# A change to a kernel

A Trainium2 kernel in raw Bass. Each change is traced through the code before it is run; then its result is given, and at the end why.

## The inputs

From the reference program:

~~~python
D_MODEL = 1024
BATCH = 1
SEQ = 128
DEPTH = 1
DEC_BATCH = 1
DEC_SEQ = 512
PAST_LEN = 128
GRID_W = 64
N_DIFF_HEADS = 4
DIFF_HEAD_DIM = 64
ATT_WIDTH = N_DIFF_HEADS * 2 * DIFF_HEAD_DIM
N_FOURIER_GROUPS = 4
FOURIER_GROUP_DIM = 128
FOURIER_WIDTH = N_FOURIER_GROUPS * FOURIER_GROUP_DIM
MIX_WIDTH = ATT_WIDTH + FOURIER_WIDTH
IN_WIDTH = 3 * ATT_WIDTH + FOURIER_WIDTH
ROPE_BASE = 10000.0
Q_BLOCK = 128
N_PEER_HEADS = 8
PEER_KEY_DIM = 256
N_KEYS = 128
N_EXPERTS = N_KEYS * N_KEYS
PEER_TOPK = 16
TOKEN_BLOCK = 128
EPS = 1e-6
kernel_name = "hybrid_diffattn_fnet_peer_dit_step"
_drawn_inputs = setup_inputs
def setup_inputs(seed: int = 0) -> dict:
    key = jax.random.key(seed)
    ks = jax.random.split(key, 24)
    f32 = jnp.float32
    nrm = lambda k, shp, sc: jax.random.normal(k, shp, f32) * sc
    D = D_MODEL
    cshape = (DEC_BATCH, DEPTH, PAST_LEN, N_DIFF_HEADS, 2 * DIFF_HEAD_DIM)
    return {
        "x_prompt": nrm(ks[0], (BATCH, SEQ, D), 1.0),
        "x_sample": nrm(ks[1], (DEC_BATCH, DEC_SEQ, D), 1.0),
        "cache_k": nrm(ks[2], cshape, 1.0),
        "cache_v": nrm(ks[3], cshape, 1.0),
        "c": nrm(ks[4], (DEC_BATCH, D), 1.0),
        "c_ctx": nrm(ks[5], (D,), 1.0),
        "w_mod": nrm(ks[6], (DEPTH, D, 6 * D), D ** -0.5),
        "b_mod": nrm(ks[7], (DEPTH, 6 * D), 0.01),
        "norm1_g": 1.0 + nrm(ks[8], (DEPTH, D), 0.05),
        "w_in": nrm(ks[9], (DEPTH, D, IN_WIDTH), D ** -0.5),
        "lam_q1": nrm(ks[10], (DEPTH, DIFF_HEAD_DIM), 0.1),
        "lam_k1": nrm(ks[11], (DEPTH, DIFF_HEAD_DIM), 0.1),
        "lam_q2": nrm(ks[12], (DEPTH, DIFF_HEAD_DIM), 0.1),
        "lam_k2": nrm(ks[13], (DEPTH, DIFF_HEAD_DIM), 0.1),
        "subln_g": 1.0 + nrm(ks[14], (DEPTH, 2 * DIFF_HEAD_DIM), 0.05),
        "w_fourier": nrm(ks[15], (DEPTH, N_FOURIER_GROUPS, FOURIER_GROUP_DIM, FOURIER_GROUP_DIM), FOURIER_GROUP_DIM ** -0.5),
        "w_out": nrm(ks[16], (DEPTH, MIX_WIDTH, D), MIX_WIDTH ** -0.5),
        "norm2_g": 1.0 + nrm(ks[17], (DEPTH, D), 0.05),
        "w_query": nrm(ks[18], (DEPTH, D, N_PEER_HEADS * PEER_KEY_DIM), D ** -0.5),
        "sub_keys": nrm(ks[19], (DEPTH, N_PEER_HEADS, 2, N_KEYS, PEER_KEY_DIM // 2), (PEER_KEY_DIM // 2) ** -0.5),
        "expert_u": nrm(ks[20], (DEPTH, N_EXPERTS, D), D ** -0.5),
        "expert_v": nrm(ks[21], (DEPTH, N_EXPERTS, D), 0.5),
        "final_g": 1.0 + nrm(ks[22], (D,), 0.05),
    }
def setup_inputs(seed=0):
    import zlib
    import numpy as np
    out = dict(_drawn_inputs(seed))
    spreads = {}
    factors = {'lam_q1': 5.712}
    for name, (base, spread) in spreads.items():
        noise = np.random.default_rng([zlib.crc32(name.encode()), seed]).standard_normal(out[name].shape)
        drawn = base * np.exp(spread * noise) if base else spread * noise
        out[name] = __import__('jax').numpy.asarray(drawn.astype(out[name].dtype))
    for name, factor in factors.items():
        out[name] = (out[name] * factor).astype(out[name].dtype)
    return out
~~~

## The kernel

This version passes the check below. Parts that the changes do not touch are left out, as marked.

~~~python
import math
from contextlib import ExitStack
import numpy as np
import concourse.bass as bass
from concourse import mybir
ds = bass.ds
P = 128
D = 1024
KD = D // P
NBLK = 5
NSMP = 4
H = 4
DH = 64
# ... lines 14 to 19 stand in the diff
PH = 8
TOPK = 16
NCAND = 80
NKEY = 128
SLOTS = PH * TOPK
LAM_INIT = 0.8 - 0.6 * math.exp(-0.3 * 0)
EPS = 1e-6
NEG = -3.0e38
WRING = 3
# ... lines 29 to 31 left out
PAIRS = NB1 // 2
SPARSE = (4, 0)
RPB = 4
RR = 8
SEG = NB1 // 4
ORDER = (1, 2, 3, 4, 0)
FIN = (4, 0, 1, 2, 3)
QUAD = 4
# ... lines 40 to 50 stand in the diff
                jobs.append((("headT", c, b - 1), "act"))
            if b == 0 and turned:
                jobs.append((("headT", turned, NBLK - 1), "act"))
    jobs += [(("fold", 0), "act"), (("fold", 1), "dve")]
    units = [(s, g) for s in range(2) for g in range(4)]
    for i, u in enumerate(units):
        jobs += [(("fcos",) + u, "act"), (("fsin",) + u, "dve")]
        if i:
            jobs.append((("fmix",) + units[i - 1], "act"))
    jobs.append((("fmix",) + units[-1], "act"))
    return jobs
def _phase2_jobs():
    jobs = []
    for b in range(NBLK):
        jobs += [(("merge", b, half), "dve") for half in range(2)]
    for b in range(NBLK):
        jobs += [(("h2T", b, half), "act") for half in range(2)]
    def query(b, g):
        return [(("query", b, g), "act"), (("score", b, g), "dve")]
    jobs += query(ORDER[0], 0) + query(ORDER[0], 1)
    for n, b in enumerate(ORDER):
        jobs += query(b, 2) + query(b, 3)
        if n + 1 < NBLK:
            jobs += query(ORDER[n + 1], 0) + query(ORDER[n + 1], 1)
    return jobs
class Banks:
    def __init__(self, jobs, nbanks):
        self.pos = {name: n for n, (name, _) in enumerate(jobs)}
        self.who = [w for _, w in jobs]
        self.nbanks = nbanks
        self.total = len(jobs)
# ... lines 82 to 85 left out
def program(nc, xall, condT, w_mod, b_mod, norm1_g, w_in, lam4, subln_g, w_fourier, w_out, norm2_g,
# ... lines 87 to 92 left out
    with ctx:
# ... lines 94 to 98 left out
        ones = sb("ones", [1, 32])
# ... lines 100 to 116 left out
        XO, G2O, MO, BO, WO, CO = 0, 5120, 7168, 13312, 18432, 35840
        ARENA = 51200
        with ExitStack() as over:
            def laid(name, shape, dt):
                return over.enter_context(nc.sbuf_tensor(name, shape, dt))
            HT_lo = laid("HT_lo", [P, KD, NBLK * P], f32r)
            over_gap = laid("over_gap", [P, BO - G2O], f32)
            HT_hi = laid("HT_hi", [P, KD, NBLK * P], f32r)
            w_lo = laid("w_lo", [P, WRING, KD, NC], f32r)
            w_hi = laid("w_hi", [P, KD, NC], f32r)
        arena = sb("arena", [P, WO])
        with nc.sbuf_tensor("arena_w", [P, ARENA - WO], f32) as arena_w:
            pass
        def cutout(lo, n, rows=slice(0, P)):
            return arena[rows, lo:lo + n] if lo < WO else arena_w[rows, lo - WO:lo - WO + n]
# ... lines 132 to 136 left out
        chunk = cutout(WO, WRING * KD * NC).rearrange("p (r k n) -> p r k n", r=WRING, k=KD)
        H1 = cutout(WO + WRING * KD * NC, 5120).rearrange("p (b d) -> p b d", b=NBLK)
        H2 = [cutout(BO, D)] + [cutout(WO + (MOD_CH + IN_CH) % WRING * KD * NC + b * D, D) for b in range(NSMP)]
        mixT = cutout(WO + WRING * KD * NC, 5120).rearrange("p (k t) -> p k t", k=KD)
        G2 = cutout(G2O, 2048).rearrange("p (c d) -> p c d", c=2)
        M = cutout(MO, 6144).rearrange("p (c w d) -> p c w d", c=2, w=3)
        SC2, SH2, G1 = range(3)
        h2T = cutout(MO, 5120).rearrange("p (k t) -> p k t", k=KD)
# ... lines 145 to 148 left out
        gbuf = cutout(WO, NKEY * P).rearrange("p (i t) -> p i t", i=NKEY)
        lhs1 = [cutout(lo + w * 512, 512).rearrange("p (t n) -> p t n", t=QUAD)
                for lo in (WO + 16384, MO + 5120) for w in range(2)]
# ... lines 152 to 180 left out
        gap = sb("gap", [P, CO - WO - 4096 - 2048 - 8 * TD - 2 * D])
        hT_hi, hT_lo = sb("hT_hi", [P, KD, TD], f32r), sb("hT_lo", [P, KD, TD], f32r)
        U_hi, U_lo = sb("U_hi", [P, 2, KD, P], f32r), sb("U_lo", [P, 2, KD, P], f32r)
        U_in = sb("U_in", [P, 2, KD, P])
        rows_mid = sb("rows_mid", [P, 2, D])
        rowr = ([cutout(BO + 1024 + r * D, D) for r in range(4)] + [rows_mid[:, r, :] for r in range(2)]
                + [rows_late[:, r, :] for r in range(2)])
        tmp2 = [U_in[:, 0].rearrange("p k n -> p (k n)"), U_in[:, 1].rearrange("p k n -> p (k n)"), V_in[:, 0]]
# ... lines 189 to 195 stand in the diff
        sig = creg[:, 14352:14368].rearrange("p (k c) -> p k c", k=KD)
        lamv = creg[:, 14368:14624].rearrange("p (w e) -> p w e", w=4)
        kT = creg[:, 0:3072].rearrange("p (h t) -> p h t", h=H)
        qT = creg[:, 3072:5632].rearrange("p (h t) -> p h t", h=H)
        V = creg[:, 5632:8704].rearrange("p (b n) -> p b n", b=6)
        WtT = creg[:, 8704:9984].rearrange("p (r s n) -> p r s n", r=2, s=5)
        ropet = creg[:, 9984:11008].rearrange("p (w n) -> p w n", w=2)
        heads = creg[:, 11008:12032].rearrange("p (r n) -> p r n", r=2)
        ropec = creg[:, 12032:12544].rearrange("p (w b e) -> p w b e", w=2, b=NSMP)
        ktc = creg[:, 13312:13824]
        F = creg[:, 9984:12544].rearrange("p (b n) -> p b n", b=NBLK)
        dftC = creg[:, 12544:12928].rearrange("p (m n) -> p m n", m=3)
        att = creg[:, 12544:13056]
        squares = creg[:, 9984:10496]
        fold = creg[:, 13824:14848].rearrange("p (m g n) -> p m g n", m=2, g=4)
        wf = creg[:, 14848:15360].rearrange("p (g n) -> p g n", g=4)
        x1_d = nc.dram_tensor("x1_scratch", (NBLK * P, D), f32, kind="Internal").ap()
        gates_d = nc.dram_tensor("gates_scratch", (NB1, P, TD), f32, kind="Internal").ap()
        h2_d = nc.dram_tensor("h2_scratch", (P, D), f32, kind="Internal").ap()
        ps = ctx.enter_context(nc.psum_tensor("ps", [P, 8, NC], f32))
        s_x = sem("s_x"); s_cond = sem("s_cond"); s_const = sem("s_const"); s_bmod = sem("s_bmod")
        s_gbc = sem("s_gbc"); s_kc = sem("s_kc"); s_vc = sem("s_vc"); s_rope = sem("s_rope")
        s_dft = sem("s_dft"); s_wq = sem("s_wq"); s_keys = sem("s_keys"); s_fing = sem("s_fing")
        s_chunk = [sem(f"s_chunk{i}") for i in range(WRING)]
# ... lines 220 to 225 left out
        s_rows = sem("s_rows"); s_bc = sem("s_bc")
        s_sq1 = sem("s_sq1"); s_var1 = sem("s_var1"); s_rstd1 = sem("s_rstd1"); s_h1 = sem("s_h1"); s_mod2 = sem("s_mod2")
        s_scores = sem("s_scores"); s_amax = sem("s_amax"); s_exp = sem("s_exp"); s_w = sem("s_w")
        s_wT = sem("s_wT"); s_wTc = sem("s_wTc"); s_pv = sem("s_pv"); s_praw = sem("s_praw"); s_asq = sem("s_asq"); s_avar = sem("s_avar")
# ... lines 230 to 238 left out
        s_uin = [sem(f"s_uin{i}") for i in range(2)]
        s_vin = [sem(f"s_vin{i}") for i in range(2)]
        s_gin = [sem(f"s_gin{i}") for i in range(2)]
        s_uhi = sem("s_uhi"); s_ulo = sem("s_ulo"); s_vhi = sem("s_vhi"); s_vlo = sem("s_vlo")
        s_a = sem("s_a"); s_ge = sem("s_ge"); s_c = sem("s_c"); s_chi = sem("s_chi"); s_clo = sem("s_clo")
        s_v = sem("s_v"); s_h2out = sem("s_h2out"); s_h2in = sem("s_h2in")
        s_row = [sem(f"s_row{i}") for i in range(RR)]
# ... lines 246 to 251 stand in the diff
        IN_ORDER = {"k": 0, "q": 1, "v": 2, "f": 3}
        IN_COL = {"q": 0, "k": 1, "v": 2, "f": 3}
        w_mod_v = w_mod.rearrange("(k p) n -> p k n", p=P)
        w_in_v = w_in.rearrange("(k p) n -> p k n", p=P)
        w_out_v = w_out.rearrange("(k p) n -> p k n", p=P)
        dftS = chunk[:, DFT_C % WRING].rearrange("p (m s) n -> p m s n", m=2)
        w_query_v = w_query.rearrange("(k p) n -> p k n", p=P)
        UNITS = [(b, h) for b in range(NBLK) for h in range(H)]
        block = ctx.enter_context(nc.Block())
        @block.sync
        def _(sp):
            for i in range(CHUNKS):
                if i == 1:
# ... lines 265 to 275 stand in the diff
                    c = i - OUT_C
                    src = w_out_v[:, :, c * NC:(c + 1) * NC]
                sp.dma_start(chunk[:, i % WRING], src).then_inc(s_chunk[i % WRING], 16)
                if i == DFT_C - 1:
                    sp.wait_ge(s_h1, NBLK)
                    sp.dma_start(dftC, dft_ch_d).then_inc(s_dft, 16)
                    sp.dma_start(wf, w_fourier).then_inc(s_dft, 16)
# ... lines 283 to 345 left out
            for n, b in enumerate(FIN):
# ... lines 347 to 350 left out
        def _(pool):
# ... lines 352 to 355 left out
            def spread_mod(j):
                pool.wait_ge(s_rows, j + 1)
                part, half = j // 2, j % 2
                for q in range(4):
                    c = q % 2
                    cols = slice(half * NC + q // 2 * HC, half * NC + (q // 2 + 1) * HC)
                    if part < 2:
                        dst = M1[:, c, 1 - part, cols]
                    else:
                        dst = G2[:, c, cols] if part == 5 else M[:, c, {2: G1, 3: SH2, 4: SC2}[part], cols]
                    pool.partition_broadcast(dst, rows[32 * q:32 * q + 1, j % 2, :], P).then_inc(s_bc, 1)
            for j in range(4):
                spread_mod(j)
            pool.wait_ge(s_bc, 16)
# ... lines 370 to 372 left out
            for j in range(4, MOD_CH):
                spread_mod(j)
            pool.wait_ge(s_bc, 4 * MOD_CH)
# ... lines 376 to 381 left out
            def stage_rows(k, i, g, count):
                at = (2 * i + g) * RR
                src = idx[:, k, at:at + RR] if isinstance(i, int) else idx[:, k, ds(at, RR)]
                pool.tensor_copy(idxn[:, g, :], src).then_inc(s_ix, 1)
# ... lines 386 to 408 left out
            for n, (table, k) in enumerate(((expert_u, 1), (expert_v, 0), (expert_v, 1))):
                with pool.Fori(0, SLOTS // 16) as i:
                    sixteen(table, k, i, (n + 1) * SLOTS // RR)
            for n, b in enumerate(FIN):
# ... lines 413 to 415 left out
        def _(act):
            act.dma_start(cond[:, :, :], condT).then_inc(s_cond, 16)
            act.dma_start(bmod, b_mod).then_inc(s_bmod, 16)
# ... lines 419 to 421 left out
            act.dma_start(gbc[:, 0, :], norm1_g.unsqueeze(0).broadcast_to([P, D])).then_inc(s_gbc, 16)
            act.dma_start(gbc[:, 1, :], norm2_g.unsqueeze(0).broadcast_to([P, D])).then_inc(s_gbc, 16)
# ... lines 424 to 428 left out
            act.activation(lam[:, 2:4], lam[:, 0:2], ACT.Exp).then_inc(s_lamexp, 1)
            act.wait_ge(s_x, 16)
            for b in range(NBLK):
                if b:
                    act.wait_ge(s_sq1, b)
                act.activation(junk, X[:, b], ACT.Square, accum_out=ss[:, b:b + 1]).then_inc(s_sq1, 1)
            def bank1(*name):
# ... lines 436 to 459 stand in the diff
                        act.wait_ge(s_fill1, B1.pos[("hT", k // 2, 1)] + 1)
                    else:
                        act.wait_ge(s_wused, KD * (ci - 1) + k + 1)
                    act.copy(w_hi[:, k, :], chunk[:, i % WRING, k, :]).then_inc(s_whi, 1)
            for b in range(NBLK):
# ... lines 465 to 472 stand in the diff
                            act.wait_ge(s_fill1, B1.pos[("headT", "k", NBLK - 1)] + 1)
                            act.wait_ge(s_out, 16)
                        act.copy(heads[:, 0, :], bank1("z", c, 0)).then_inc(s_act1, 1)
                        if ci == 0:
                            act.wait_ge(s_act1, B1.emptied(B1.pos[("z", "k", 0)])[1])
                            act.dma_start(state_k, heads[:, 0, :]).then_inc(s_out, 16)
                    else:
                        dst = kT if c == "k" else qT
                        at = (b - 1) * P if c == "q" or b == 1 else b * P
# ... lines 482 to 498 stand in the diff
            units = [(s, g) for s in range(2) for g in range(4)]
            def mix_out(u):
                s, g = u
                src = bank1("fmix", s, g)
                if s == 0:
                    act.copy(mixT[:, 4 + g, 0:P], src[:, 0:P]).then_inc(s_act1, 1)
                else:
                    act.copy(mixT[:, 4 + g, P:NBLK * P], src).then_inc(s_act1, 1)
            for i, u in enumerate(units):
                w = NC if u[0] else P
                src = bank1("fcos", *u)
                act.copy(fstage[:, i % 2, 0, 0:w], src[:, 0:w]).then_inc(s_act1, 1)
# ... lines 511 to 515 left out
            def exps(i):
                b, h = UNITS[i]
                for m in range(2):
# ... lines 519 to 524 left out
                    act.activation(dst, ps[:, 2 * m:2 * m + z_, 0:n_], ACT.Exp, bias=amax[:, i % 2, m:m + 1],
# ... lines 526 to 540 left out
                act.copy(att, ps[:, 6, :]).then_inc(s_praw, 1)
                act.wait_ge(s_praw, b + 1)
                for h in range(H):
                    ins = act.activation(squares[:, h * P:(h + 1) * P], att[:, h * P:(h + 1) * P], ACT.Square,
                                         accum_out=ss4[:, 0, h:h + 1])
                ins.then_inc(s_asq, 1)
            def att_out(b):
                act.wait_ge(s_attT, b + 1)
                act.activation(mixT[:, 0:4, b * P:(b + 1) * P], ps[:, 7, :].rearrange("p (h t) -> p h t", h=H),
                               ACT.Copy, scale=lam[:, 7:8]).then_inc(s_mix, 1)
            act.wait_ge(s_lam, 1)
            exps(0)
            for i in range(len(UNITS) + 3):
                if i + 1 < len(UNITS):
                    exps(i + 1)
                if i < len(UNITS):
                    weights_out(i)
                if i % H == 0 and i:
                    att_squares(i // H - 1)
                if i % H == 2 and i > H:
                    att_out(i // H - 1)
# ... lines 562 to 569 left out
            for b in range(NBLK):
                for half in range(2):
                    src = bank2("h2T", b, half).rearrange("p (k t) -> p k t", k=4)
                    act.copy(h2T[:, 4 * half:4 * half + 4, b * P:(b + 1) * P], src).then_inc(s_act2, 1)
            def one_hot(q):
# ... lines 575 to 580 left out
                act.activation(lhs1[q % LR], lhs1[q % LR], ACT.Relu, bias=1.0, scale=-1.0).then_inc(s_lhs1, 1)
# ... lines 582 to 606 left out
            for n, b in enumerate(ORDER):
# ... lines 608 to 655 left out
            for n, b in enumerate(FIN):
# ... lines 657 to 660 left out
        def _(dve):
            steps = [0]
            def link(ins):
                steps[0] += 1
                ins.then_inc(s_step, 1)
                dve.wait_ge(s_step, steps[0])
            dve.wait_ge(s_setp, 1)
            dve.tensor_copy(places[:, :], iota[:, 0:TOPK])
            link(dve.memset(sil[:, :, :, :], 0.0))
            dve.memset(ones[:, :], 1.0).then_inc(s_set, 1)
            dve.wait_ge(s_exps, 1)
            link(dve.tensor_scalar(sig, sig, 1.0, None, ALU.add))
            link(dve.reciprocal(sig, sig))
            dve.tensor_tensor(sil[:, :, :, 0], cond[:, :, :], sig, ALU.mult).then_inc(s_sil, 1)
            dve.wait_ge(s_const, 48)
            link(dve.tensor_tensor(lamv[:, 0:2, :], lamv[:, 0:2, :], lamv[:, 2:4, :], ALU.mult))
            dve.tensor_reduce(lam[:, 0:2], lamv[:, 0:2, :], AX.X, ALU.add).then_inc(s_lamsum, 1)
            dve.wait_ge(s_lamexp, 1)
            link(dve.tensor_tensor(lam[:, 4:5], lam[:, 3:4], lam[:, 2:3], ALU.subtract))
            link(dve.tensor_scalar(lam[:, 5:6], lam[:, 4:5], -LAM_INIT, None, ALU.add))
            dve.tensor_scalar(lam[:, 7:8], gsub[:, :], 1.0 - LAM_INIT, None, ALU.mult).then_inc(s_lam, 1)
            dve.wait_ge(s_sq1, NBLK)
            dve.tensor_scalar(ss[:, :], ss[:, :], 1.0 / D, EPS, ALU.mult, ALU.add).then_inc(s_var1, 1)
            dve.wait_ge(s_bc, 16)
            dve.wait_ge(s_gbc, 32)
            for c in range(2):
                link(dve.scalar_tensor_tensor(out=M1[:, c, 0, :], in0=M1[:, c, 0, :], scalar=1.0,
                                              in1=gbc[:, 0, :], op0=ALU.add, op1=ALU.mult))
            dve.wait_ge(s_rstd1, 1)
            for b in range(NBLK):
                c = min(b, 1)
# ... lines 692 to 702 stand in the diff
                return ps[:, i % 8, :]
            def rope(c, b, count):
                z = bank1("z", c, b)
                if b >= 2:
                    dve.wait_ge(s_fill1, B1.pos[("headT", c, b - 2)] + 1)
                elif c == "q":
                    dve.wait_ge(s_fill1, B1.pos[("headT", "k", 3)] + 1)
                if count:
# ... lines 711 to 716 left out
                cos = ropec[:, 0, b - 1, :].unsqueeze(1).broadcast_to([P, 8, DH])
                sin = ropec[:, 1, b - 1, :].rearrange("p (u w e) -> p u w e", u=2, w=2)
                dve.tensor_tensor(t0, zg, cos, ALU.mult)
                for w in range(2):
                    sw = sin[:, :, w, :].unsqueeze(1).broadcast_to([P, 8, 2, 16])
                    ins = dve.tensor_tensor(t1[:, :, :, w, :], zu[:, :, :, 1 - w, :], sw, ALU.mult)
                steps[0] += 1
                ins.then_inc(s_step, 1)
# ... lines 725 to 731 stand in the diff
                                      ALU.subtract).then_inc(s_wlo, 1)
            for b in range(NBLK):
                for half in range(2):
                    dve.wait_ge(s_hthi, 2 * b + half + 1)
                    at = (slice(None), slice(4 * half, 4 * half + 4), slice(b * P, (b + 1) * P))
                    dve.tensor_tensor(HT_lo[at], ps[:, B1.pos[("hT", b, half)] % 8, :].rearrange("p (k t) -> p k t", k=4),
                                      HT_hi[at].bitcast(f32), ALU.subtract).then_inc(s_dve1, 1)
            weights_low(0)
            dve.wait_ge(s_rope, 32)
            count = 2 * NBLK
            for ci, c in enumerate(("k", "q")):
# ... lines 743 to 752 stand in the diff
            for i, u in enumerate(units):
                w = NC if u[0] else P
                src = bank1("fsin", *u)
                if i >= 2:
                    dve.wait_ge(s_fill1, B1.pos[("fmix",) + units[i - 2]] + 1)
                dve.tensor_copy(fstage[:, i % 2, 1, 0:w], src[:, 0:w]).then_inc(s_dve1, 1)
            dve.wait_ge(s_lam, 1)
# ... lines 760 to 768 left out
            def combine(i):
# ... lines 770 to 772 left out
                link(dve.reciprocal(asum[:, i % 2, :], asum[:, i % 2, :]))
                dve.tensor_tensor(asum[:, i % 2, 1:2], asum[:, i % 2, 1:2], lam[:, 5:6], ALU.mult)
                if i >= 2:
                    dve.wait_ge(s_wT, i - 1)
                link(dve.tensor_scalar(Wt[:, i % 2, 0:n_], probs[:, i % 2, 0, 0:n_], asum[:, i % 2, 0:1], None, ALU.mult))
                dve.scalar_tensor_tensor(out=Wt[:, i % 2, 0:n_], in0=probs[:, i % 2, 1, 0:n_], scalar=asum[:, i % 2, 1:2],
                                         in1=Wt[:, i % 2, 0:n_], op0=ALU.mult, op1=ALU.add).then_inc(s_w, 1)
            def att_var(b):
                dve.wait_ge(s_asq, b + 1)
                dve.tensor_scalar(ss4[:, 0, :], ss4[:, 0, :], 1.0 / P, EPS, ALU.mult, ALU.add).then_inc(s_avar, 1)
            def att_norm(b):
                dve.wait_ge(s_arstd, b + 1)
                a = att.rearrange("p (h e) -> p h e", h=H)
                dve.tensor_tensor(a, a, ss4[:, 1, :].unsqueeze(2).broadcast_to([P, H, P]), ALU.mult).then_inc(s_att, 1)
# ... lines 787 to 798 left out
                dve.wait_ge(s_fill2, i + 1)
                return ps[:, i % 4, :]
            def make_h2(b):
                c = min(b, 1)
                dve.wait_ge(s_sq2, b + 1)
                dve.tensor_scalar(ss[:, b:b + 1], ss[:, b:b + 1], 1.0 / D, EPS, ALU.mult, ALU.add).then_inc(s_var2, 1)
                dve.wait_ge(s_rstd2, b + 1)
                link(dve.scalar_tensor_tensor(out=H2[b], in0=X[:, b], scalar=rstd[:, b:b + 1],
                                              in1=M[:, c, SC2, :], op0=ALU.mult, op1=ALU.mult))
                dve.tensor_tensor(H2[b], H2[b], M[:, c, SH2, :], ALU.add).then_inc(s_h2, 1)
            for b in range(NBLK):
                c = min(b, 1)
                dve.wait_ge(s_xr[b], 16)
                for half in range(2):
                    cols = slice(half * NC, (half + 1) * NC)
                    src = bank2("merge", b, half)
                    dve.tensor_tensor(H2[b][:, cols], src, M[:, c, G1, cols], ALU.mult).then_inc(s_dve2, 1)
                    dve.wait_ge(s_dve2, B2.emptied(B2.pos[("merge", b, half)])[1])
                    dve.tensor_tensor(X[:, b, cols], X[:, b, cols], H2[b][:, cols], ALU.add).then_inc(s_x1, 1)
                if b:
# ... lines 819 to 829 left out
            def key_tops(b, g, bd=0, share=(0, 0, 0)):
# ... lines 831 to 834 left out
                for c, (hh, w) in enumerate(chains):
# ... lines 836 to 841 left out
                for c, (hh, w) in enumerate(chains):
# ... lines 843 to 845 left out
                for c, (hh, w) in enumerate(chains):
# ... lines 847 to 851 left out
            def pair_tops(g, bd=0, share=(0, 0, 0)):
                hs = slice(2 * g, 2 * g + 2)
                dve.tensor_tensor(cand[:, :, 0:16], best[:, hs, 0, 0:1].broadcast_to([P, 2, 16]),
                                  best[:, hs, 1, :], ALU.add)
                dve.tensor_tensor(cand[:, :, 72:80], best[:, hs, 0, 8:16],
                                  best[:, hs, 1, 0:1].broadcast_to([P, 2, 8]), ALU.add)
                sums = note(dve.tensor_tensor(cand[:, :, 16:72].rearrange("p h (i j) -> p h i j", i=7),
                                              best[:, hs, 0, 1:8].unsqueeze(3).broadcast_to([P, 2, 7, 8]),
                                              best[:, hs, 1, 0:8].unsqueeze(2).broadcast_to([P, 2, 7, 8]), ALU.add))
# ... lines 861 to 879 left out
            def select(n, bd=0, share=(0, 0, 0, 0)):
                b = ORDER[n]
                link(dve.tensor_copy(gsum[:, 1, :], top[:, :, 0]))
# ... lines 883 to 885 left out
                link(dve.tensor_copy(idxf.rearrange("p h w j -> p (h w j)"), besti[:, :, :, :].rearrange("p h w j -> p (h w j)")))
                dve.tensor_scalar(posb[:, :, :], pos[:, :, :], 3, None, ALU.logical_shift_right)
                link(dve.tensor_scalar(pos[:, :, :], pos[:, :, :], 7, None, ALU.bitwise_and))
                link(dve.scalar_tensor_tensor(out=far, in0=flat(posb), scalar=9.0, in1=flat(pos),
                                              op0=ALU.is_equal, op1=ALU.mult))
                dve.tensor_scalar(rowf, flat(posb), -1.0, 0.0, ALU.add, ALU.max)
                dve.tensor_scalar(colf, flat(posb), 1.0, 8.0, ALU.is_equal, ALU.mult)
                link(dve.tensor_tensor(lowf, flat(pos), far, ALU.subtract))
                dve.tensor_tensor(ranks[:, 0, :], rowf, far, ALU.add)
                link(dve.tensor_tensor(ranks[:, 1, :], colf, lowf, ALU.add))
                if bd:
                    dve.wait_ge(s_selfill, bd)
                for w in range(2):
                    gate_quads(bd, share[2 * w])
                    link(dve.tensor_tensor(onehot, ranks[:, w, :].unsqueeze(2).broadcast_to([P, SLOTS, TOPK]),
                                           places[:, :].unsqueeze(1).broadcast_to([P, SLOTS, TOPK]), ALU.is_equal))
                    o4 = onehot.rearrange("p (h s) j -> p h s j", h=PH)
                    eqs = note(dve.tensor_tensor(o4, o4, idxf[:, :, w, :].unsqueeze(2).broadcast_to([P, PH, TOPK, TOPK]), ALU.mult))
                    gate_quads(bd, share[2 * w + 1])
                    dve.wait_ge(s_step, eqs)
                    for n_ in (8, 4, 2):
                        link(dve.tensor_tensor(onehot[:, :, 0:n_], onehot[:, :, 0:n_], onehot[:, :, n_:2 * n_], ALU.add))
                    link(dve.tensor_tensor(sel[:, w, :], onehot[:, :, 0], onehot[:, :, 1], ALU.add))
                dve.tensor_copy(sel1[:, n % 2, :], sel[:, 1, :])
                if b in SPARSE:
                    dve.scalar_tensor_tensor(out=idx[:, SPARSE.index(b), :], in0=sel[:, 0, :], scalar=float(NKEY), in1=sel[:, 1, :],
                                             op0=ALU.mult, op1=ALU.add).then_inc(s_idx, 1)
            def gate_weights(n):
                b = ORDER[n]
                dve.wait_ge(s_gexp, n + 1)
                link(dve.tensor_reduce(gsum[:, 0, :], top[:, :, :], AX.X, ALU.add))
                link(dve.reciprocal(gsum[:, 0, :], gsum[:, 0, :]))
                dve.tensor_tensor(gates[:, min(b, 1), :].rearrange("p (h j) -> p h j", h=PH), top[:, :, :],
                                  gsum[:, 0, :].unsqueeze(2).broadcast_to([P, PH, TOPK]), ALU.mult).then_inc(s_gate, 1)
            def gate_rows(b, p):
# ... lines 921 to 925 left out
                for t in range(QUAD):
                    at = p * QUAD + t
                    ins = dve.tensor_scalar(rhs1[q % RR1][:, t, :], iota[:, :], selT[:, b % 2, 0, at:at + 1],
                                            selT[:, b % 2, 1, at:at + 1], ALU.is_equal, ALU.mult)
# ... lines 930 to 952 left out
            dve.tensor_scalar(downb, iota[:, :], -1.0, None, ALU.mult)
            link(dve.memset(onesb, 0.0))
            dve.memset(onesb[0:1, :], 1.0)
            for n, b in enumerate(ORDER):
# ... lines 957 to 959 left out
            def experts(i, last, row):
                for j in range(2):
# ... lines 962 to 964 left out
                    dve.tensor_tensor(act_t[:, j], act_t[:, j], gate_in[:, j], ALU.mult).then_inc(s_c, 1)
# ... lines 966 to 975 left out
            def dot_row(k):
                def go(i, q):
# ... lines 978 to 980 left out
                    at = (i - 16 * k) * 8 + q
                    dst = dots[:, k, at:at + 1] if isinstance(at, int) else dots[:, k, ds(at, 1)]
                    dve.scalar_tensor_tensor(out=rowr[q], in0=rowr[q], scalar=1.0, in1=h2row[k],
                                             op0=ALU.mult, op1=ALU.mult, accum_out=dst).then_inc(s_used, 1)
                return go
            def add_row(k):
                def go(i, q):
                    dve.wait_ge(s_row[q], 16 * (i + 1))
                    dve.wait_ge(s_used, i * 8 + q)
                    at = (i - 32 - 16 * k) * 8 + q
                    c = dots[:, k, at:at + 1] if isinstance(at, int) else dots[:, k, ds(at, 1)]
                    dve.scalar_tensor_tensor(out=accS[:, k], in0=rowr[q], scalar=c, in1=accS[:, k],
                                             op0=ALU.mult, op1=ALU.add).then_inc(s_used, 1)
                return go
            def coefs(k):
                dve.wait_ge(s_gelu, k + 1)
                dve.tensor_tensor(dots[:, k, :], dots[:, k, :], gates[:, 1 - k, :], ALU.mult).then_inc(s_coef, 1)
                dve.wait_ge(s_coef, k + 1)
            def residual(n):
# ... lines 1000 to 1002 left out
                if b in SPARSE:
# ... lines 1004 to 1006 left out
                    link(dve.tensor_tensor(a, a, G2[:, min(b, 1), :], ALU.mult))
                else:
                    dve.wait_ge(s_v, NB1)
                    a = tmp2[b - 1]
                    link(dve.tensor_tensor(a.rearrange("p (h d) -> p h d", h=2), ps[:, 2 * b:2 * b + 2, :],
                                           G2[:, 1, :].rearrange("p (h d) -> p h d", h=2), ALU.mult))
                dve.tensor_tensor(XF[:, b], XF[:, b], a, ALU.add).then_inc(s_x2, 1)
            def norm3(n):
# ... lines 1015 to 1018 left out
                dve.tensor_scalar(ss[:, b:b + 1], ss[:, b:b + 1], 1.0 / D, EPS, ALU.mult, ALU.add).then_inc(s_var3, 1)
                dve.wait_ge(s_rstd3, n + 1)
                dve.scalar_tensor_tensor(out=XF[:, b], in0=XF[:, b], scalar=rstd[:, b:b + 1], in1=fing,
                                         op0=ALU.mult, op1=ALU.mult).then_inc(s_y, 1)
# ... lines 1023 to 1047 left out
        def _(pe):
            def bank1(*name):
                i = B1.pos[name]
                if i >= 8:
                    who, n = B1.emptied(i - 8)
                    pe.wait_ge(s_act1 if who == "act" else s_dve1, n)
                return ps[:, i % 8, :]
            def chunk_ready(i):
                pe.wait_ge(s_chunk[i % WRING], 16 * (i // WRING + 1))
# ... lines 1057 to 1076 stand in the diff
            for h in range(H):
                last = nc.tensor.transpose(out[:, h * P:(h + 1) * P], ktc[:, h * P:(h + 1) * P], ident[:, :])
            last.then_inc(s_fill1, 1)
            for b in range(NBLK):
                pe.wait_ge(s_h1, b + 1)
                for half in range(2):
                    out = bank1("hT", b, half)
                    for k in range(4):
                        last = nc.tensor.transpose(out[:, k * P:(k + 1) * P],
# ... lines 1086 to 1092 stand in the diff
                pe.wait_ge(s_dve1, B1.emptied(B1.pos[("hT", b, 1)])[1])
                tok = slice(b * P, (b + 1) * P)
                for k in range(KD):
                    if b == 0:
                        pe.wait_ge(s_wlo, KD * IN_ORDER[c] + k + 1)
                    nc.tensor.matmul(out, HT_hi[:, k, tok], w_hi[:, k, :], start=(k == 0), stop=False)
                    last = nc.tensor.matmul(out, HT_lo[:, k, tok], w_hi[:, k, :], start=False, stop=False)
                    if b == NBLK - 1:
                        last.then_inc(s_wused, 1)
                    last = nc.tensor.matmul(out, HT_hi[:, k, tok], w_lo[:, i % WRING, k, :],
                                            start=False, stop=(k == KD - 1))
                last.then_inc(s_fill1, 1)
                if b == NBLK - 1:
                    pe.wait_ge(s_fill1, B1.pos[("z", c, b)] + 1)
                    pe.nop().then_inc(s_chunk_used, 1)
            def headT(c, b):
                out = bank1("headT", c, b)
                who, n = B1.emptied(B1.pos[("z", c, b)])
                pe.wait_ge(s_act1 if who == "act" else s_dve1, n)
# ... lines 1112 to 1118 stand in the diff
                        headT(c, b - 1)
                    if b == 0 and turned:
                        headT(turned, NBLK - 1)
            pe.wait_ge(s_dft, 32)
            chunk_ready(DFT_C)
            for m in range(2):
                nc.tensor.matmul(bank1("fold", m), dftC[:, 2 * m, :], wf, start=True, stop=True).then_inc(s_fill1, 1)
            units = [(s, g) for s in range(2) for g in range(4)]
            def fourier_pos(u):
                s, g = u
                for m, name in enumerate(("fcos", "fsin")):
                    out = bank1(name, s, g)
                    fcols = slice(g * P, (g + 1) * P)
# ... lines 1132 to 1137 left out
            def fourier_ch(u):
                s, g = u
                i = units.index(u)
                w = NC if s else P
# ... lines 1142 to 1147 left out
            for i, u in enumerate(units):
# ... lines 1149 to 1153 left out
            pe.nop().then_inc(s_chunk_used, 1)
# ... lines 1155 to 1157 left out
            def scores(i):
                b, h = UNITS[i]
                for m in range(2):
                    if i:
                        pe.wait_ge(s_exp, 2 * (i - 1) + m + 1)
                    part = slice(DH * m, DH * m + DH)
# ... lines 1164 to 1218 left out
            chunk_ready(OUT_C)
            chunk_ready(OUT_C + 1)
            for b in range(NBLK):
                for half in range(2):
                    out = bank2("merge", b, half)
                    for k in range(KD):
                        last = nc.tensor.matmul(out, mixT[:, k, b * P:(b + 1) * P], chunk[:, (OUT_C + half) % WRING, k, :],
                                                start=(k == 0), stop=(k == KD - 1))
# ... lines 1227 to 1235 left out
            def query(b, g, j):
# ... lines 1237 to 1239 left out
                for k in range(KD):
                    last = nc.tensor.matmul(out[:, j * P:(j + 1) * P], wq[:, k, c:c + P] if k < 7 else wq7[:, c:c + P],
                                            h2T[:, k, b * P:(b + 1) * P],
                                            start=(k == 0), stop=(k == KD - 1))
# ... lines 1244 to 1256 left out
            def selT_fill(b):
# ... lines 1258 to 1261 left out
                for w, src in enumerate((sel[:, 0, :], gates[:, 1, :])):
                    last = nc.tensor.transpose(out[:, w * P:(w + 1) * P], src, ident[:, :])
# ... lines 1264 to 1295 left out
            for n, b in enumerate(ORDER):
# ... lines 1297 to 1313 left out
            def scores_u(n, j, first):
# ... lines 1315 to 1317 left out
                for k in range(KD):
                    last = products3(ps[:, j, 0:TD], U_hi[:, j, k, :], U_lo[:, j, k, :],
                                     hT_hi[:, k, :], hT_lo[:, k, :], k == 0, k == KD - 1)
                last.then_inc(s_a, 1)
            def sums_v(n, j, start, stop):
                pe.wait_ge(s_clo, n + 1)
                pe.wait_ge(s_vlo, n + 1)
                for b in range(NDEN):
                    tok = slice(b * P, (b + 1) * P)
                    for half in range(2):
                        col = slice(half * NC, (half + 1) * NC)
# ... lines 1329 to 1346 left out
def _constants():
# ... lines 1348 to 1354 left out
    sign = np.concatenate([-np.ones(16), np.ones(16)] * 2).astype(np.float32)
# ... lines 1356 to 1365 left out
def kernel(**inputs):
# ... lines 1367 to 1370 left out
    arrays = {
        "xall": np.concatenate([g["x_prompt"].reshape(P, D), g["x_sample"].reshape(NSMP * P, D)]),
        "condT": np.stack([g["c_ctx"].reshape(D), g["c"].reshape(D)]).reshape(2, KD, P).transpose(2, 1, 0),
        "w_mod": g["w_mod"][0], "b_mod": g["b_mod"], "norm1_g": g["norm1_g"][0], "w_in": g["w_in"][0],
# ... lines 1375 to 1379 left out
        "expert_uT": g["expert_u"][0].reshape(NB1, P, KD, P).transpose(0, 3, 2, 1), "expert_v": g["expert_v"][0], "final_g": g["final_g"],
        "cache_k": g["cache_k"].reshape(P, NC), "cache_v": g["cache_v"].reshape(P, NC),
# ... lines 1382 to 1386 left out
    args = [nc.dram_tensor(f"in_{k}", v.shape, f32, kind="ExternalInput").ap() for k, v in arrays.items()]
    outs = {"y": (NBLK * P, D), "state_k": (P, NC), "state_v": (P, NC)}
    args += [nc.dram_tensor(f"out_{k}", s, f32, kind="ExternalOutput").ap() for k, s in outs.items()]
# ... lines 1390 to 1394 left out
~~~

## The check

Each version is built for the chip and then run in the instruction-level simulator with its race detector on. The run must end, and the outputs must be finite and agree with the reference within bounds. A version can fail by a data race, a semaphore race, a deadlock, NaN or inf, wrong values, a read of memory that it has not written, or a refusal by the build. The simulator fills memory that was never written with NaN and refuses most reads of bytes that still belong to an earlier tile.

## Change 1, to the kernel above

~~~diff
--- before.py
+++ after.py
@@ -14,6 +14,7 @@
 NC = 512
 HC = NC // 2
 MOD_CH = 12
+MOD_FIRST = 6
 IN_CH = 4
 OUT_CH = 2
 KEYS_S = 640
@@ -40,11 +41,21 @@
 QUADS = P // QUAD
 HALFQ = QUADS // 2
 LR, RR1 = 4, 4
+def mods_ahead(ci):
+    return [MOD_FIRST + 2 * (ci - 1) + w for w in range(2)]
+def chunk_order():
+    order = [("mod", j) for j in range(MOD_FIRST)]
+    for ci in range(IN_CH):
+        order += [("mod", j) for j in mods_ahead(ci)] if ci else []
+        order.append(("in", ci))
+    return {name: i for i, name in enumerate(order)}
 def _phase1_jobs():
-    jobs = [(("mod", j), "act") for j in range(MOD_CH)]
+    jobs = [(("mod", j), "act") for j in range(MOD_FIRST)]
     jobs.append((("keyT", "cache"), "act"))
     jobs += [(("hT", b, half), "dve") for b in range(NBLK) for half in range(2)]
-    for c, turned in (("k", None), ("q", "k"), ("v", "q"), ("f", None)):
+    for ci, (c, turned) in enumerate((("k", None), ("q", "k"), ("v", "q"), ("f", None))):
+        if ci:
+            jobs += [(("mod", j), "act") for j in mods_ahead(ci)]
         for b in range(NBLK):
             jobs.append((("z", c, b), "dve" if c in ("k", "q") and b else "act"))
             if b and c in ("k", "q"):
@@ -189,7 +200,8 @@
         creg = cutout(CO, 15360)
         bmod = cutout(CO, 6144, slice(0, 1))
         gbc = creg[:, 6144:8192].rearrange("p (w d) -> p w d", w=2)
-        rows = creg[:, 8192:8704].rearrange("p (r n) -> p r n", r=2)
+        rows = creg[:, 8704:9216].rearrange("p (r n) -> p r n", r=2)
+        bmod_late = cutout(WO + WRING * KD * NC + 4096, 1024, slice(0, 1))
         M1 = creg[:, 9216:13312].rearrange("p (c w d) -> p c w d", c=2, w=2)
         sil = creg[:, 13824:14336].rearrange("p (k c m) -> p k c m", k=KD, c=2)
         cond = creg[:, 14336:14352].rearrange("p (k c) -> p k c", k=KD)
@@ -246,6 +258,7 @@
         s_used = sem("s_used"); s_gelu = sem("s_gelu"); s_coef = sem("s_coef")
         s_x2 = sem("s_x2"); s_sq3 = sem("s_sq3"); s_var3 = sem("s_var3"); s_rstd3 = sem("s_rstd3"); s_y = sem("s_y")
         s_step = sem("s_step"); s_setp = sem("s_setp")
+        CHUNK = chunk_order()
         DFT_C = MOD_CH + IN_CH
         OUT_C = DFT_C + 1
         CHUNKS = OUT_C + OUT_CH
@@ -265,11 +278,10 @@
                     sp.dma_start(X, xall.rearrange("(b p) d -> p b d", p=P)).then_inc(s_x, 16)
                 if i >= WRING:
                     sp.wait_ge(s_chunk_used, i - WRING + 1)
-                if i < MOD_CH:
-                    src = w_mod_v[:, :, i * NC:(i + 1) * NC]
-                elif i < DFT_C:
-                    c = [IN_COL[x] for x in ("k", "q", "v", "f")][i - MOD_CH]
-                    src = w_in_v[:, :, c * NC:(c + 1) * NC]
+                if i < DFT_C:
+                    kind, at = list(CHUNK)[i]
+                    c = at if kind == "mod" else [IN_COL[x] for x in ("k", "q", "v", "f")][at]
+                    src = (w_mod_v if kind == "mod" else w_in_v)[:, :, c * NC:(c + 1) * NC]
                 elif i == DFT_C:
                     src = dft_seq_d
                 else:
@@ -436,24 +448,25 @@
                 i = B1.pos[name]
                 act.wait_ge(s_fill1, i + 1)
                 return ps[:, i % 8, :]
-            for j in range(MOD_CH):
+            def mod_out(j):
                 src = bank1("mod", j)
                 if j >= 2:
                     act.wait_ge(s_bc, 4 * (j - 1))
                 act.copy(rows[:, j % 2, :], src[:, 0:HC]).then_inc(s_rows, 1)
                 act.wait_ge(s_rows, j + 1)
                 act.nop().then_inc(s_act1, 1)
+            for j in range(MOD_FIRST):
+                mod_out(j)
             def heads_out(name, dst):
                 act.activation(dst, bank1(*name).rearrange("p (h t) -> p h t", h=H), ACT.Copy,
                                scale=DH ** -0.5 if name[1] == "q" else 1.0).then_inc(s_act1, 1)
-            act.wait_ge(s_mod2, 1)
             act.wait_ge(s_h1, NBLK)
             act.dma_start(ropec[:, 0], cos_d).then_inc(s_rope, 16)
             act.dma_start(ropec[:, 1], sin_d).then_inc(s_rope, 16)
             act.dma_start(V[:, 1, :], cache_v).then_inc(s_vc, 16)
             heads_out(("keyT", "cache"), kT[:, :, P:2 * P])
             def weights_high(ci):
-                i = MOD_CH + ci
+                i = CHUNK["in", ci]
                 act.wait_ge(s_chunk[i % WRING], 16 * (i // WRING + 1))
                 for k in range(KD):
                     if ci == 0:
@@ -465,8 +478,15 @@
                 for half in range(2):
                     src = bank1("hT", b, half).rearrange("p (k t) -> p k t", k=4)
                     act.copy(HT_hi[:, 4 * half:4 * half + 4, b * P:(b + 1) * P], src).then_inc(s_hthi, 1)
+            act.dma_start(bmod_late, b_mod[:, 8 * NC:10 * NC]).then_inc(s_bmod, 16)
             weights_high(0)
+            def between(ci):
+                mod_out(mods_ahead(ci)[0])
+                weights_high(ci)
+                mod_out(mods_ahead(ci)[1])
             for ci, c in enumerate(("k", "q")):
+                if ci:
+                    between(1)
                 for b in range(NBLK):
                     if b == 0:
                         if ci:
@@ -482,17 +502,18 @@
                         heads_out(("headT", c, b - 1), dst[:, :, at:at + P])
                     if b == 0 and ci:
                         heads_out(("headT", "k", NBLK - 1), kT[:, :, 5 * P:6 * P])
-                    if b == NBLK - 1:
-                        weights_high(ci + 1)
+            between(2)
+            act.dma_start(bmod_late, b_mod[:, 10 * NC:12 * NC]).then_inc(s_bmod, 16)
             for b in range(NBLK):
                 vb = 0 if b == 0 else b + 1
+                if b == 2:
+                    act.wait_ge(s_mod2, 1)
                 act.copy(V[:, vb, :], bank1("z", "v", b)).then_inc(s_act1, 1)
                 if b == 0:
                     act.wait_ge(s_act1, B1.emptied(B1.pos[("z", "v", 0)])[1])
                     act.dma_start(state_v, V[:, 0, :]).then_inc(s_out, 16)
                     heads_out(("headT", "q", NBLK - 1), qT[:, :, 4 * P:5 * P])
-                if b == NBLK - 2:
-                    weights_high(3)
+            between(3)
             for b in range(NBLK):
                 act.copy(F[:, b, :], bank1("z", "f", b)).then_inc(s_act1, 1)
             act.copy(fold[:, 0], bank1("fold", 0).rearrange("p (g n) -> p g n", g=4)).then_inc(s_act1, 1)
@@ -692,11 +713,6 @@
                 link(dve.scalar_tensor_tensor(out=H1[:, b], in0=X[:, b], scalar=rstd[:, b:b + 1],
                                               in1=M1[:, c, 0, :], op0=ALU.mult, op1=ALU.mult))
                 dve.tensor_tensor(H1[:, b], H1[:, b], M1[:, c, 1, :], ALU.add).then_inc(s_h1, 1)
-            dve.wait_ge(s_bc, 4 * MOD_CH)
-            for c in range(2):
-                link(dve.scalar_tensor_tensor(out=M[:, c, SC2, :], in0=M[:, c, SC2, :], scalar=1.0,
-                                              in1=gbc[:, 1, :], op0=ALU.add, op1=ALU.mult))
-            dve.nop().then_inc(s_mod2, 1)
             def bank1(*name):
                 i = B1.pos[name]
                 dve.wait_ge(s_fill1, i + 1)
@@ -725,7 +741,7 @@
                 dve.wait_ge(s_step, steps[0])
                 dve.tensor_tensor(out, ropet[:, 0, :], ropet[:, 1, :], ALU.add).then_inc(s_dve1, 1)
             def weights_low(ci):
-                slot = (MOD_CH + ci) % WRING
+                slot = CHUNK["in", ci] % WRING
                 for k in range(KD):
                     dve.wait_ge(s_whi, KD * ci + k + 1)
                     dve.tensor_tensor(w_lo[:, slot, k, :], chunk[:, slot, k, :], w_hi[:, k, :].bitcast(f32),
@@ -743,10 +759,14 @@
                 for b in range(1, NBLK):
                     if b == 2 and c == "k":
                         dve.wait_ge(s_out, 16)
-                    if b == NBLK - 1:
-                        weights_low(ci + 1)
                     rope(c, b, count)
                     count += 1
+                weights_low(ci + 1)
+            dve.wait_ge(s_bc, 4 * 10)
+            for c in range(2):
+                link(dve.scalar_tensor_tensor(out=M[:, c, SC2, :], in0=M[:, c, SC2, :], scalar=1.0,
+                                              in1=gbc[:, 1, :], op0=ALU.add, op1=ALU.mult))
+            dve.nop().then_inc(s_mod2, 1)
             weights_low(3)
             dve.tensor_copy(fold[:, 1], bank1("fold", 1).rearrange("p (g n) -> p g n", g=4)).then_inc(s_dve1, 1)
             units = [(s, g) for s in range(2) for g in range(4)]
@@ -1057,20 +1077,25 @@
             pe.wait_ge(s_sil, 1)
             pe.wait_ge(s_set, 1)
             pe.wait_ge(s_bmod, 16)
-            for j in range(MOD_CH):
+            def modulation(j):
                 out = bank1("mod", j)
-                chunk_ready(j)
+                i = CHUNK["mod", j]
+                chunk_ready(i)
                 for k in range(KD):
                     for q in range(4):
                         last = nc.tensor.matmul(out[32 * q:32 * q + 32, 0:HC], sil[:, k, q % 2, :],
-                                                chunk[:, j % WRING, k, q // 2 * HC:(q // 2 + 1) * HC],
+                                                chunk[:, i % WRING, k, q // 2 * HC:(q // 2 + 1) * HC],
                                                 start=(k == 0), stop=False)
                 last.then_inc(s_chunk_used, 1)
+                if j >= 8:
+                    pe.wait_ge(s_bmod, 32 if j < 10 else 48)
                 for q in range(4):
-                    at = j * NC + q // 2 * HC
-                    last = nc.tensor.matmul(out[32 * q:32 * q + 32, 0:HC], ones[:, :], bmod[:, at:at + HC],
-                                            start=False, stop=True)
+                    at = q // 2 * HC
+                    bias = bmod[:, j * NC + at:j * NC + at + HC] if j < 8 else bmod_late[:, j % 2 * NC + at:j % 2 * NC + at + HC]
+                    last = nc.tensor.matmul(out[32 * q:32 * q + 32, 0:HC], ones[:, :], bias, start=False, stop=True)
                 last.then_inc(s_fill1, 1)
+            for j in range(MOD_FIRST):
+                modulation(j)
             pe.wait_ge(s_const, 48)
             pe.wait_ge(s_kc, 16)
             out = bank1("keyT", "cache")
@@ -1086,7 +1111,7 @@
                                                    H1[:, b, (4 * half + k) * P:(4 * half + k + 1) * P], ident[:, :])
                     last.then_inc(s_fill1, 1)
             def z(c, b):
-                i = MOD_CH + IN_ORDER[c]
+                i = CHUNK["in", IN_ORDER[c]]
                 out = bank1("z", c, b)
                 if b == 0:
                     chunk_ready(i)
@@ -1112,7 +1137,9 @@
                 for h in range(H):
                     last = nc.tensor.transpose(out[:, h * P:(h + 1) * P], heads[:, b % 2, h * P:(h + 1) * P], ident[:, :])
                 last.then_inc(s_fill1, 1)
-            for c, turned in (("k", None), ("q", "k"), ("v", "q"), ("f", None)):
+            for ci, (c, turned) in enumerate((("k", None), ("q", "k"), ("v", "q"), ("f", None))):
+                for j in mods_ahead(ci) if ci else ():
+                    modulation(j)
                 for b in range(NBLK):
                     z(c, b)
                     if b and c in ("k", "q"):
~~~

### Trace

1. Hunks in order.
- `MOD_FIRST = 6`, `mods_ahead`, `chunk_order`, `_phase1_jobs`: modulations 6..11 become jobs between the input projections. This touches PSUM bank numbers and the `s_act1` counts.
- `rows` moves from creg 8192:8704 to 8704:9216. `bmod_late` is new: 1024 columns in partition 0 of the arena.
- `CHUNK` gives the load order to SP.
- act: `mod_out`, `between`, two `bmod_late` DMAs on `s_bmod`; the `s_mod2` wait moves to V block 2.
- dve: the SC2 scaling moves after the q ropes, its wait becomes `4 * 10`, and `weights_low` takes a new slot and place.
- pe: `modulation(j)` uses bank, chunk and bias by j; `z` uses `CHUNK`.

2. Chunk indices. mod0..5 = 0..5, in0 = 6, mod6/7 = 7/8, in1 = 9, mod8/9 = 10/11, in2 = 12, mod10/11 = 13/14, in3 = 15. That makes 16 names, equal to `DFT_C`. Every input chunk is in slot 0; the late mods take slots 1 and 2. PE consumes in the same order, so `s_chunk_used` counts agree. Load 9 waits for 7, which includes the nop after z(k,4); by then `w_lo` slot 0, which shares the bytes of chunk slot 0, has been read. `weights_high(1)` waits `s_chunk[0]` for 64: loads 0, 3, 6, 9. Consistent. The mod weight columns come from `at`, which is j, and the projection columns from `IN_COL`; both are right.

3. Do the act increments follow the job list? Positions: mod0..5 0..5, keyT 6, hT 7..16, z k0 17 through headT k3 25, mod6 26, mod7 27, z q0 28, headT k4 29, through headT q3 37, mod8/9 38/39, z v0 40, headT q4 41, z v1..4 42..45, mod10/11 46/47, z f0..4 48..52. Act emits mod6, mod7, z q0, headT k4 and so on; then mod8, mod9, z v0, headT q4, v1..v4, mod10, mod11, F. The orders are identical, so each `emptied` count names the intended bank.

4. Deadlock at the first join: PE at mod6 (bank 2) needs position 18, emptied by rope; mod7 (bank 3) needs headT k0. Chunk 7 needs `s_chunk_used` 5, chunk 8 needs 6. Act runs mod_out(6), then `weights_high(1)`, which needs z(k,4) finished and chunk 9. PE does not need mod7's evacuation until position 31. DVE runs `weights_low(1)` after rope(k,4), then z(q,0) opens. There is no cycle.

5. Middle join: mod8 needs position 30 (dve) and mod9 position 31 (act). DVE finishes the q ropes and `weights_low(2)`, then waits `s_bc` for 40. That needs mod_out(9), which needs only PE and `weights_high(2)`. Act waits `s_mod2` at V block 2, after it has issued mod_out(9). The wait is satisfiable.
Last join: mod10 needs position 38, mod11 position 39. `weights_low(3)` waits for act's `between(3)`, which follows the V copies. It goes through.

6. Is `bmod_late` free when loaded? It lies at 18432+12288+4096 = 34816 to 35840, the bytes of H1[4], above `w_hi` (30720:34816). Act issues the DMA after waiting `s_fill1` for hT(4,1), the last transpose of H1[4]. The second DMA follows mod_out(9), whose fill wait covers PE's bias matmuls 8 and 9. `s_bmod` reaches 32 only after the first 16 was consumed, and 48 only after 32. Bias columns: j=8 at 0, j=9 at 512, and likewise 10 and 11, matching the slices 8*NC and 10*NC. mixT reaches these bytes only with fmix, after mod11. Each use is closed.

7. Do the early reads of `bmod` survive the overlays? kT covers 0:3072, and j<6 read there before keyT fills. j=6,7 read 3072:4096 under qT; qT's first write waits for headT(q,0), issued after mod7 on PE, whose matmuls complete in program order. V0 lies over column 5632 and up, which no bias read uses now. The order holds.

8. `gbc[:, 1]` is 7168:8192, which is V[3] and V[4]. Those are written at b=2 and b=3, after `act.wait_ge(s_mod2, 1)`. V[1] and V[2] lie over `gbc[:, 0]`, finished by `s_h1`. `sil` is 13824:14336, below `fold`; the fold copies wait for fills after mod11. M1 is dead after `s_h1`. The SC2 halves are mods 8 and 9, so 40 is the exact count for the scaling; G1 and SH2 are included as well.

9. Who reads `rows` last, and what follows on its bytes? Columns 8704:9216 are also the start of `WtT = creg[:, 8704:9984]`. Pool reads `rows[:, 0]` for j=10 and `rows[:, 1]` for j=11, raising `s_bc` to 44 and 48. Act's mod_out(10) waits 36 and mod_out(11) waits 40, so act does not learn of the last eight broadcasts from these waits. DVE formerly waited `4 * MOD_CH` and passed that on by `s_mod2`; now it waits 40. The only remaining wait for 48 in the printed code is Pool's own.

10. Is there another path from Pool to the WtT writer? WtT region r=0 is 8704:9344, used from attention unit 0. Its writing line is in omitted code, but the writer must be act or dve, since transposed weights arrive through PSUM, which Pool cannot access (the Trainium skill, PSUM page). The printed waits ahead of attention are `s_lam`, `s_fill1`, `s_act1` and `s_dve1`. PE's modulation, folds and z wait for act or dve banks, never `s_bc`. Bank 47's reuse needs act's copy to `rows`, not Pool's read. Pool's omitted lines after the wait for 48 could signal something, which cannot be decided here; nothing printed before attention waits for such a signal. The Fourier phase puts much time between the two accesses, but time is not order: the Trainium skill's big-picture page has engines independent unless a semaphore joins them.

11. Other consequences of the lost 48: G2's last halves (mods 10, 11) are read by `residual`. That comes after row gathers staged by Pool beyond its own wait for 48, so `s_row` appears to carry the order. That access is probably covered. V[5] at 8192:8704 no longer meets `rows`.

12. Operands: `bias` is a [1,256] fp32 SBUF slice in partition 0 against `ones` [1,32], legal as before. The modulation output covers all four quadrants with `start` at k=0, so `src[:, 0:HC]` is fully written for the act copy.

13. Weighing: chunk order, bank counts, bias reloads and the V overlays all close. One edge is missing, between Pool's broadcasts of `rows` for mods 10 and 11 and the first writes of WtT on the same columns. Values would most likely be right because of the long gap, so the race detector is what should meet it. The doubt is an omitted Pool signal. The forecast is a data race.

Verdict before the run: it fails with a data race (chance of passing: 36 in 100).

### Result

The version failed with a data race.

~~~text
RaceCondition: Single-core race (core 0)
WRITE(arena_w) without proper synchronization with prior op READ(arena_w) which is Pool instruction #52, but this WRITE is only synchronized with Pool instructions through #51.
Prior Instruction I-284 :  PL PartitionBroadcast wait:S[s_rows]>=11 out=[dt.float32@arena_set+5120:[[18432, 128], [1, 256]]] in=[dt.float32@arena_w_set+26112:[[32768, 1], [1, 256]]] isa_opcode=240 verify=True op_name=PartitionBroadcast _channels=128  update:S[s_bc]++1
Current Instruction I-1125 : ACT TensorCopy wait:S[s_wT]>=1 out=[dt.float32@arena_w_set+26112:[[32768, 128], [1, 128]]] in=[dt.float32@ps_set+2048:[[4096, 128], [1, 128]]]  update:S[s_wTc]++1
~~~

## Trying a fix

Steps 9 and 10 found it. Prior is the `j=10`, `q=0` broadcast from `rows[:, 0]` (26112 = `CO - WO` + 8704), writing G2 at 5120; current is ACT's first `WtT` copy. Act needs `s_bc` at 48; waiting before `exps(0)` also orders what follows its exponentials.

~~~diff
--- before.py
+++ after.py
@@ -571,4 +571,5 @@
                                ACT.Copy, scale=lam[:, 7:8]).then_inc(s_mix, 1)
             act.wait_ge(s_lam, 1)
+            act.wait_ge(s_bc, 4 * MOD_CH)
             exps(0)
             for i in range(len(UNITS) + 3):
~~~

Twelve modulations of four broadcasts raise `s_bc` to exactly 48, so act's wait covers every read of `rows` before any `WtT` copy. Act has already issued `mod_out(11)` by then, and Pool's broadcasts need nothing from attention, so no cycle appears. The early SC2 scaling with its wait for 40 stays. The remaining risk is a second overlay race later in the run that this one hid, perhaps in left-out lines. Chance of passing: 84 in 100.

The patched version passed the check.

The run confirms that the one wait closes the reported pair and that nothing else fails in the simulator; the patched version was not run on a chip. It cures the fault. It gives up only ACT's freedom to start attention's exponentials before Pool's last eight broadcasts are done; the change's chunk order and DVE's wait for `4 * 10` stay. That Pool's broadcasts need nothing from attention, and that ACT makes every `WtT` copy, rest partly on left-out lines, and the run agreed.

## Why change 1 failed

Engines are ordered only by semaphores: this is the rule of the Trainium skill's big-picture page. Before the change, `rows` lay at creg 8192:8704, outside `WtT`, and DVE's wait for `4 * MOD_CH` reached ACT by `s_mod2`.

On a chip nothing would hold ACT back, but the Fourier work lies between the two accesses, so whether `G2` would be spoiled is not run and unclear.

The trace in hindsight. The forecast was right. Step 9 decided it, with the exact columns and the counts 36, 40, 44 and 48. Step 10 rested on left-out lines for the `WtT` writer and for a possible Pool signal; the message settles both for the reported pair: an ACT copy out of PSUM, and no signal that orders it after the read.

Four statements are false, none touching the verdict. Step 5: mod_out(9) "needs only PE and `weights_high(2)`"; it also waits for `s_bc` >= 32, Pool's broadcasts through mod 7, which do not depend on mod_out(9), so the wait can still be met. Step 10: "Bank 47's reuse"; position 47 is bank 7, since there are 8 banks. Step 10 again: its list of the printed waits ahead of attention leaves out others, such as `s_dft` and `s_chunk`, which SP's loads raise. Step 11: "G2's last halves (mods 10, 11)"; part 5 is the whole of `G2`, as `half` takes 0 and 1.

Step 11's guess that `s_row` carries the order to `residual` rests on unprinted Pool and DVE lines, and the runs leave it open: the failing run stopped at another pair, and in the patched version ACT's new wait likely reaches DVE as well, for instance by `s_asq`, though the call of `att_var` is left out.

To carry over. When a buffer is moved or a wait's count is lowered, list the buffer's last readers and check that the next writer of its bytes is ordered after every one of them, by its own wait or through another engine's.
